# Pool-queue wait absorption around the MoE gather, scatter and overflow index copies

A Trainium2 kernel in raw Bass, reviewed for correctness before it was run.

## The reference

~~~python
import jax, jax.numpy as jnp
from jax import lax
import numpy as np
D_MODEL = 1024
BATCH = 1
SEQ = 512
DEPTH = 2
DEC_BATCH = 8
DEC_SEQ = 1
PAST_LEN = 1024
PAGE_SIZE = 128
SB_HEADS = 8
SB_HEAD_DIM = 64
D_SB = SB_HEADS * SB_HEAD_DIM
Q_BLOCK = 128
SB_BIAS_INIT = -7.0
POOL_WINDOWS = (2, 4, 8, 16)
N_POOL_GROUPS = len(POOL_WINDOWS)
D_POOL = D_MODEL // 2
POOL_GD = D_POOL // N_POOL_GROUPS
POOL_HIST = max(POOL_WINDOWS) - 1
D_CONV = D_MODEL
CONV_WIDTH = 31
CONV_HIST = CONV_WIDTH - 1
N_EXPERT_GROUPS = 4
EXPERTS_PER_GROUP = 4
N_EXPERTS = N_EXPERT_GROUPS * EXPERTS_PER_GROUP
TOP_K_IN_GROUP = 2
D_EXPERT = D_MODEL // 2
D_PLE = 256
N_AB_LAYERS = (DEPTH + 1) // 2
N_C_LAYERS = DEPTH // 2
EPS = 1e-6
kernel_name = 'stickbreak_pool_conformer_hmoe_decoder_step'
def rmsnorm(x, g):
    xf = x.astype(jnp.float32)
    y = xf * lax.rsqrt(jnp.mean(xf * xf, axis=-1, keepdims=True) + EPS)
    return (y * g.astype(jnp.float32)).astype(x.dtype)
def layernorm(x, g, b):
    xf = x.astype(jnp.float32)
    mu = jnp.mean(xf, axis=-1, keepdims=True)
    xc = xf - mu
    y = xc * lax.rsqrt(jnp.mean(xc * xc, axis=-1, keepdims=True) + EPS)
    return (y * g.astype(jnp.float32) + b.astype(jnp.float32)).astype(x.dtype)
def sb_block(q, k, v, bias, q_pos, k_pos):
    z = jnp.einsum('bqhd,bkhd->bhqk', q, k, preferred_element_type=jnp.float32) * (SB_HEAD_DIM ** -0.5)
    z = z + bias.astype(jnp.float32)[None, :, None, None]
    causal = (k_pos[None, :] < q_pos[:, None])[None, None]
    log_stay = jnp.where(causal, jax.nn.log_sigmoid(-z), 0.0)
    between = lax.cumsum(log_stay, axis=3, reverse=True) - log_stay
    weight = jnp.where(causal, jnp.exp(jax.nn.log_sigmoid(z) + between), 0.0)
    return jnp.einsum('bhqk,bkhd->bqhd', weight.astype(v.dtype), v)
def sb_attention(q, k, v, bias, pos0):
    b, tq, h, dh = q.shape
    tk = k.shape[1]
    k_pos = jnp.arange(tk)
    q_pos = pos0 + jnp.arange(tq)
    if tq <= Q_BLOCK:
        return sb_block(q, k, v, bias, q_pos, k_pos)
    nb = tq // Q_BLOCK
    qb = q.reshape(b, nb, Q_BLOCK, h, dh).transpose(1, 0, 2, 3, 4)
    pb = q_pos.reshape(nb, Q_BLOCK)
    ob = lax.map(lambda a: sb_block(a[0], k, v, bias, a[1], k_pos), (qb, pb))
    return ob.transpose(1, 0, 2, 3, 4).reshape(b, tq, h, dh)
def multiscale_pool(u, hist, pos0):
    t = u.shape[1]
    xp = jnp.concatenate([hist.astype(u.dtype), u], axis=1)
    xf = xp.astype(jnp.float32)
    cs = jnp.concatenate([jnp.zeros_like(xf[:, :1]), jnp.cumsum(xf, axis=1)], axis=1)
    pos = pos0 + jnp.arange(t)
    outs = []
    for g, w in enumerate(POOL_WINDOWS):
        c = slice(g * POOL_GD, (g + 1) * POOL_GD)
        s = cs[:, POOL_HIST + 1:POOL_HIST + 1 + t, c] - cs[:, POOL_HIST + 1 - w:POOL_HIST + 1 - w + t, c]
        cnt = jnp.minimum(pos + 1, w).astype(jnp.float32)
        outs.append(s / cnt[None, :, None])
    pooled = jnp.concatenate(outs, axis=-1) - u.astype(jnp.float32)
    return pooled.astype(u.dtype), xp[:, -POOL_HIST:]
def conformer_conv(h, hist, w_in, w_dw, b_dw, ln_g, ln_b, w_out):
    a, g = jnp.split(h @ w_in, 2, axis=-1)
    u = a * jax.nn.sigmoid(g)
    up = jnp.concatenate([hist.astype(u.dtype), u], axis=1)
    y = lax.conv_general_dilated(up, w_dw[:, None, :].astype(up.dtype), window_strides=(1,), padding='VALID',
                                 dimension_numbers=('NWC', 'WIO', 'NWC'), feature_group_count=D_CONV) + b_dw
    y = jax.nn.silu(layernorm(y, ln_g, ln_b))
    return y @ w_out, up[:, -CONV_HIST:]
def hier_moe(x, w_rg, b_rg, w_re, b_re, w_gate, w_up, w_down):
    shp = x.shape
    xf = x.reshape(-1, D_MODEL)
    n = xf.shape[0]
    g_logits = (xf @ w_rg + b_rg).astype(jnp.float32)
    g_prob = jax.nn.softmax(g_logits, axis=-1)
    _, g_idx = lax.top_k(g_logits, 1)
    p_group = jnp.take_along_axis(g_prob, g_idx, axis=-1)
    e_logits = (xf @ w_re + b_re).astype(jnp.float32).reshape(n, N_EXPERT_GROUPS, EXPERTS_PER_GROUP)
    e_in = jnp.take_along_axis(e_logits, g_idx[:, :, None], axis=1)[:, 0]
    e_val, e_idx = lax.top_k(e_in, TOP_K_IN_GROUP)
    w_sel = jax.nn.softmax(e_val, axis=-1) * p_group
    expert_id = g_idx * EXPERTS_PER_GROUP + e_idx
    combine = jnp.sum(jax.nn.one_hot(expert_id, N_EXPERTS, dtype=jnp.float32) * w_sel[..., None], axis=1).astype(x.dtype)
    y = jnp.zeros_like(xf)
    for e in range(N_EXPERTS):
        hid = jax.nn.silu(xf @ w_gate[e]) * (xf @ w_up[e])
        y = y + combine[:, e:e + 1] * (hid @ w_down[e])
    return y.reshape(shp)
def per_layer_embedding(h, p, w_ple, w_pg, b_pg, g_pg):
    gate = jax.nn.sigmoid((rmsnorm(h, g_pg) @ w_pg + b_pg).astype(jnp.float32))
    return h + (gate * (p @ w_ple).astype(jnp.float32)).astype(h.dtype)
def trunk(x, p, pos0, past_k, past_v, pool_hist, conv_hist, prm):
    b, t, _ = x.shape
    h = x
    new_k, new_v, new_pool, new_conv = [], [], [], []
    for i in range(DEPTH):
        hn = rmsnorm(h, prm['norm_mix'][i])
        li = i // 2
        if i % 2 == 0:
            proj = hn @ prm['w_in_ab'][li]
            q = proj[..., :D_SB].reshape(b, t, SB_HEADS, SB_HEAD_DIM)
            k = proj[..., D_SB:2 * D_SB].reshape(b, t, SB_HEADS, SB_HEAD_DIM)
            v = proj[..., 2 * D_SB:3 * D_SB].reshape(b, t, SB_HEADS, SB_HEAD_DIM)
            u = proj[..., 3 * D_SB:]
            k_all = jnp.concatenate([past_k[li].astype(k.dtype), k], axis=1)
            v_all = jnp.concatenate([past_v[li].astype(v.dtype), v], axis=1)
            o_sb = sb_attention(q, k_all, v_all, prm['sb_bias'][li], pos0).reshape(b, t, D_SB)
            pooled, pool_state = multiscale_pool(u, pool_hist[li], pos0)
            o_pool = jnp.einsum('btgc,gcd->btgd', pooled.reshape(b, t, N_POOL_GROUPS, POOL_GD),
                                prm['w_pool'][li]).reshape(b, t, D_POOL) * prm['pool_scale'][li]
            mix = jnp.concatenate([o_sb, o_pool], axis=-1) @ prm['w_out_ab'][li]
            new_k.append(k)
            new_v.append(v)
            new_pool.append(pool_state)
        else:
            mix, conv_state = conformer_conv(hn, conv_hist[li], prm['w_in_c'][li], prm['w_dw'][li], prm['b_dw'][li],
                                             prm['ln_g_c'][li], prm['ln_b_c'][li], prm['w_out_c'][li])
            new_conv.append(conv_state)
        h = h + mix
        h = h + hier_moe(rmsnorm(h, prm['norm_ffn'][i]), prm['w_rg'][i], prm['b_rg'][i], prm['w_re'][i], prm['b_re'][i],
                         prm['w_gate_e'][i], prm['w_up_e'][i], prm['w_down_e'][i])
        h = per_layer_embedding(h, p[i], prm['w_ple'][i], prm['w_ple_gate'][i], prm['b_ple_gate'][i], prm['g_ple_gate'][i])
    y = rmsnorm(h, prm['norm_final'])
    return y, jnp.stack(new_k), jnp.stack(new_v), jnp.stack(new_pool), jnp.stack(new_conv)
def setup_inputs(seed: int = 0) -> dict:
    key = jax.random.key(seed)
    ks = iter(jax.random.split(key, 48))
    def nrm(shape, scale=1.0):
        return jax.random.normal(next(ks), shape, jnp.float32) * scale
    n_pages = PAST_LEN // PAGE_SIZE
    n_used = DEC_BATCH * n_pages
    n_phys = n_used + n_used // 4
    page_table = jax.random.permutation(next(ks), n_phys)[:n_used].reshape(DEC_BATCH, n_pages).astype(jnp.int32)
    return {
        'x_prompt': nrm((BATCH, SEQ, D_MODEL)),
        'x_sample': nrm((DEC_BATCH, DEC_SEQ, D_MODEL)),
        'p_prompt': nrm((DEPTH, BATCH, SEQ, D_PLE)),
        'p_sample': nrm((DEPTH, DEC_BATCH, DEC_SEQ, D_PLE)),
        'cache_k': nrm((N_AB_LAYERS, n_phys, PAGE_SIZE, SB_HEADS, SB_HEAD_DIM)),
        'cache_v': nrm((N_AB_LAYERS, n_phys, PAGE_SIZE, SB_HEADS, SB_HEAD_DIM)),
        'state_pool': nrm((N_AB_LAYERS, DEC_BATCH, POOL_HIST, D_POOL)),
        'state_conv': nrm((N_C_LAYERS, DEC_BATCH, CONV_HIST, D_CONV), 0.5),
        'page_table': page_table,
        'norm_mix': 1.0 + nrm((DEPTH, D_MODEL), 0.02),
        'norm_ffn': 1.0 + nrm((DEPTH, D_MODEL), 0.02),
        'norm_final': 1.0 + nrm((D_MODEL,), 0.02),
        'w_in_ab': nrm((N_AB_LAYERS, D_MODEL, 3 * D_SB + D_POOL), D_MODEL ** -0.5),
        'sb_bias': SB_BIAS_INIT + nrm((N_AB_LAYERS, SB_HEADS), 0.5),
        'w_pool': nrm((N_AB_LAYERS, N_POOL_GROUPS, POOL_GD, POOL_GD), POOL_GD ** -0.5),
        'pool_scale': 1.0 + nrm((N_AB_LAYERS, D_POOL), 0.02),
        'w_out_ab': nrm((N_AB_LAYERS, D_SB + D_POOL, D_MODEL), (D_SB + D_POOL) ** -0.5),
        'w_in_c': nrm((N_C_LAYERS, D_MODEL, 2 * D_CONV), D_MODEL ** -0.5),
        'w_dw': nrm((N_C_LAYERS, CONV_WIDTH, D_CONV), CONV_WIDTH ** -0.5),
        'b_dw': nrm((N_C_LAYERS, D_CONV), 0.02),
        'ln_g_c': 1.0 + nrm((N_C_LAYERS, D_CONV), 0.02),
        'ln_b_c': nrm((N_C_LAYERS, D_CONV), 0.02),
        'w_out_c': nrm((N_C_LAYERS, D_CONV, D_MODEL), D_CONV ** -0.5),
        'w_rg': nrm((DEPTH, D_MODEL, N_EXPERT_GROUPS), D_MODEL ** -0.5),
        'b_rg': nrm((DEPTH, N_EXPERT_GROUPS), 0.01),
        'w_re': nrm((DEPTH, D_MODEL, N_EXPERTS), D_MODEL ** -0.5),
        'b_re': nrm((DEPTH, N_EXPERTS), 0.01),
        'w_gate_e': nrm((DEPTH, N_EXPERTS, D_MODEL, D_EXPERT), D_MODEL ** -0.5),
        'w_up_e': nrm((DEPTH, N_EXPERTS, D_MODEL, D_EXPERT), D_MODEL ** -0.5),
        'w_down_e': nrm((DEPTH, N_EXPERTS, D_EXPERT, D_MODEL), D_EXPERT ** -0.5),
        'w_ple': nrm((DEPTH, D_PLE, D_MODEL), D_PLE ** -0.5),
        'w_ple_gate': nrm((DEPTH, D_MODEL, D_MODEL), D_MODEL ** -0.5),
        'b_ple_gate': nrm((DEPTH, D_MODEL), 0.02),
        'g_ple_gate': 1.0 + nrm((DEPTH, D_MODEL), 0.02),
    }
def reference(x_prompt, x_sample, p_prompt, p_sample, cache_k, cache_v, state_pool, state_conv, page_table,
              norm_mix, norm_ffn, norm_final, w_in_ab, sb_bias, w_pool, pool_scale, w_out_ab,
              w_in_c, w_dw, b_dw, ln_g_c, ln_b_c, w_out_c,
              w_rg, b_rg, w_re, b_re, w_gate_e, w_up_e, w_down_e,
              w_ple, w_ple_gate, b_ple_gate, g_ple_gate):
    prm = dict(norm_mix=norm_mix, norm_ffn=norm_ffn, norm_final=norm_final, w_in_ab=w_in_ab, sb_bias=sb_bias,
               w_pool=w_pool, pool_scale=pool_scale, w_out_ab=w_out_ab, w_in_c=w_in_c, w_dw=w_dw, b_dw=b_dw,
               ln_g_c=ln_g_c, ln_b_c=ln_b_c, w_out_c=w_out_c, w_rg=w_rg, b_rg=b_rg, w_re=w_re, b_re=b_re,
               w_gate_e=w_gate_e, w_up_e=w_up_e, w_down_e=w_down_e, w_ple=w_ple, w_ple_gate=w_ple_gate,
               b_ple_gate=b_ple_gate, g_ple_gate=g_ple_gate)
    bp = x_prompt.shape[0]
    n_ab = w_in_ab.shape[0]
    n_c = w_in_c.shape[0]
    empty_kv = jnp.zeros((n_ab, bp, 0, SB_HEADS, SB_HEAD_DIM), x_prompt.dtype)
    zero_pool = jnp.zeros((n_ab, bp, POOL_HIST, D_POOL), x_prompt.dtype)
    zero_conv = jnp.zeros((n_c, bp, CONV_HIST, D_CONV), x_prompt.dtype)
    y_prompt, k_prompt, v_prompt, pool_prompt, conv_prompt = trunk(
        x_prompt, p_prompt, 0, empty_kv, empty_kv, zero_pool, zero_conv, prm)
    db, n_pages = page_table.shape
    past_len = n_pages * PAGE_SIZE
    past_k = cache_k[:, page_table].reshape(n_ab, db, past_len, SB_HEADS, SB_HEAD_DIM)
    past_v = cache_v[:, page_table].reshape(n_ab, db, past_len, SB_HEADS, SB_HEAD_DIM)
    y_sample, k_sample, v_sample, pool_sample, conv_sample = trunk(
        x_sample, p_sample, past_len, past_k, past_v, state_pool, state_conv, prm)
    return (y_prompt, y_sample, k_prompt, v_prompt, pool_prompt, conv_prompt, k_sample, v_sample, pool_sample, conv_sample)
_drawn_inputs = setup_inputs
def setup_inputs(seed=0):
    import zlib
    import numpy as np
    out = dict(_drawn_inputs(seed))
    spreads = {}
    factors = {'norm_final': 8.038,
     'sb_bias': 27.992,
     'ln_g_c': 3.764,
     'ln_b_c': 3.519,
     'b_rg': 4.049,
     'b_re': 5.4,
     'b_ple_gate': 23.265,
     'g_ple_gate': 22.88,
     'cache_k': 8.0,
     'cache_v': 8.0}
    for name, (base, spread) in spreads.items():
        noise = np.random.default_rng([zlib.crc32(name.encode()), seed]).standard_normal(out[name].shape)
        drawn = base * np.exp(spread * noise) if base else spread * noise
        out[name] = __import__('jax').numpy.asarray(drawn.astype(out[name].dtype))
    for name, factor in factors.items():
        out[name] = (out[name] * factor).astype(out[name].dtype)
    return out
~~~

## The kernel before

This version passed the check below.

Parts that the change does not touch are left out, as marked.

~~~python
from contextlib import ExitStack
import concourse.bass as bass
from concourse import mybir
ALU = mybir.AluOpType
ACT = mybir.ActivationFunctionType
F32 = mybir.dt.float32
I32 = mybir.dt.int32
AX = mybir.AxisListType.X
P = 128
D = 1024
KT = D // P
TP, TS = 512, 8
T = TP + TS
HALF = T // 2
RT, NRT = 104, 5
SBH, DH = 8, 64
PAGES, PAGE = 8, 128
N_PHYS = 80
DPOOL, PW = 512, (2, 4, 8, 16)
HIST = 15
CW, CHIST = 31, 30
NG, NPG = 4, 4
NE = NG * NPG
F = 512
FT = F // P
DPLE = 256
EPS = 1e-6
CAP = 128
BLK = 5
UNUSED = float(1 << 20)
RING = 6
PAD = 16
CPAD = 30
CONV_DVE = 5
MULT = 1.0 / D
G_MIX, G_FFN, G_FIN, B_DW, LN_G, LN_B, B_PG, G_PG, P_SC = 0, 16, 32, 40, 48, 56, 64, 80, 96
N_PRM = 100
# ... lines 38 to 52 left out
UNITS, FIRST_EXPERT = unit_plan()
UNIT = {u: n for n, u in enumerate(UNITS)}
# ... lines 55 to 76 left out
    order += [("v", i, "act") for i in range(3)] + [("u", m, "dve") for m in range(4)]
    order += [("qrow", 0, "act")] + [("krow", i, "dve") for i in range(3)] + [("urow", 0, "dve")]
    order += [("cs", 0, "dve"), ("vs", 0, "dve")]
    order += [("poolproj", m, "dve") for m in range(4)] + [("wout", m, "dve") for m in range(KT)]
    norm(1)
    moe(0)
    norm(2)
    ple(0)
    norm(3)
    order += [("chist", i, "dve") for i in range(2)]
    for m in range(KT):
        order += [("cg", m, "act"), ("ca", m, "dve")]
    order += [("crow", 0, "act"), ("csrow", 0, "act")]
    order += [("conv", m, "act") for m in range(CONV_DVE, KT)]
    order += [("mean", 0, "act"), ("var", 0, "act")]
    order += [("woutc", m, "dve") for m in range(KT)]
    norm(4)
    moe(1)
    norm(5)
    ple(1)
    norm(6)
    order += [("y", i, "act") for i in range(5)]
    jobs, drains = {}, {"act": 0, "dve": 0}
    for n, (name, i, engine) in enumerate(order):
        drains[engine] += 1
        jobs[(name, i)] = (n, engine, drains[engine])
    return jobs
JOBS = dense_plan()
BY_NUMBER = sorted(JOBS.values())
def decoder_step(nc, a, out):
    with ExitStack() as ctx:
        def sb(name, shape, dt=F32):
            return ctx.enter_context(nc.sbuf_tensor(name, shape, dt))
        def sem(name):
            return ctx.enter_context(nc.semaphore(name))
        x_rows = [nc.dram_tensor(f"x_rows{i}", (T, D), F32, kind="Internal").ap() for i in range(2)]
        y_rows = [nc.dram_tensor(f"y_rows{i}", (2 * T, D), F32, kind="Internal").ap() for i in range(2)]
        q_rows = nc.dram_tensor("q_rows", (TS, 512), F32, kind="Internal").ap()
        ps = ctx.enter_context(nc.psum_tensor("ps", [P, 8, 512], F32))
        ps_flat = ps[:].rearrange("p a b -> p (a b)")
        def slot(n):
            return ps[:, 2 * (n % 4):2 * (n % 4) + 2, :]
        hT = sb("hT", [P, KT, T])
        xnT = sb("xnT", [P, KT, T])
        ring = sb("ring", [P, RING, 4096])
        sq = sb("sq", [P, 2, 528])
        rms = sb("rms", [P, T])
        rstd = sb("rstd", [P, T])
        ident = sb("ident", [P, P])
        tri = sb("tri", [P, P])
        before = sb("before", [P, P])
        ones = sb("ones", [P, P])
        prm = sb("prm", [P, N_PRM])
        wdw = sb("wdw", [P, KT, CW])
        wpool = sb("wpool", [P, 4, P])
        eps = sb("eps", [P, 1])
        one = sb("one", [P, 1])
        sbb = sb("sbb", [P, SBH])
        cfix = sb("cfix", [P, 4, 16])
        tab_i = sb("tab_i", [P, 2, NE * BLK], I32)
        idx = sb("idx", [P, 2, 2], I32)
        spare = sb("spare", [P, 2], I32)
        flag = sb("flag", [1, 1], I32)
        wts = sb("wts", [RT, 2, NRT])
        pt = sb("pt", [1, TS * PAGES], I32)
        arena = sb("arena", [P, 16100])
        class Arena:
            def __init__(self, at=0):
                self.at = at
            def __call__(self, *shape, rows=P):
                size = 1
                for s in shape:
                    size *= s
                v = arena[0:rows, self.at:self.at + size]
                self.at += size
                assert self.at <= 16100, self.at
                if len(shape) == 2:
                    v = v.rearrange("p (a b) -> p a b", a=shape[0])
                if len(shape) == 3:
                    v = v.rearrange("p (a b c) -> p a b c", a=shape[0], b=shape[1])
                return v
        ar = Arena()
        x_tok = ar(4, D)
        x_smp = ar(D, rows=TS)
        prm_rows = ar(P, rows=N_PRM)
        dw_rows = ar(D, rows=CW)
        ar = Arena()
        qT = ar(4, T)
        kT = ar(4, T)
        v_tok = ar(NRT, 512)
        up = ar(4, PAD + T)
        spans = ar.at
        zs = ar(2, 1280)
        ex = ar(2, 1280)
        qbc = ar(2, 512)
        zz = ar(TS, PAGES, SBH)
        zl = ar(TS, PAGES, SBH)
        zr = qbc.rearrange("p a (b g h) -> p (a b) g h", b=TS, g=PAGES)[:, 0:TS]
        ar = Arena(spans)
        k_tok = ar(NRT, 512)
        q_row = ar(2, 512, rows=TS)
        u_row = ar(512, rows=HIST)
        hist_rows = ar(512, rows=TS * HIST)
        hist = ar(4, TS, HIST + 1)
        ar = Arena()
        xg = ar(2, D)
        xgT = ar(KT, CAP)
        sil = ar(F)
        hid = ar(F)
        hidT = ar(FT, CAP)
        yo = ar(2, D)
        xr = ar(2, D, rows=RT)
        wr = ar(KT, 20)
        br = ar(20, rows=RT)
        lg = ar(NRT, 20, rows=RT)
        rs = ar(40, NRT * 4, rows=RT)
        m1 = ar(NRT, NG, NPG, rows=RT)
        m2 = ar(NRT, NG, NPG, rows=RT)
        mt = ar(NRT, NG, NPG, rows=RT)
        cnt = ar(NRT, NE, rows=RT)
        sel_c = ar(10, CAP, rows=RT)
        sel_b = ar(10, NE * BLK, rows=RT)
        iot = ar(CAP, rows=RT)
# ... lines 200 to 353 left out
                for b in range(TS):
                    n = UNIT[(kind, b)]
                    free_wait(n)
                    dst = unit(n).rearrange("p (g c) -> p g c", g=PAGES)
                    for g in range(PAGES):
                        page = sp.value_load(pt[0:1, b * PAGES + g:b * PAGES + g + 1], min_val=0, max_val=N_PHYS - 1)
                        sp.dma_start(dst[:, g:g + 1, :],
                                     pages[bass.ds(page, 1)].rearrange("a s c -> s a c")
                                     ).then_inc(s_cland[n % RING], 16)
            load(UNIT[("w_out_ab", 0)])
            load(UNIT[("w_out_ab", 1)])
            for layer in range(2):
                if layer:
                    for u in (("w_in_c", 0), ("w_in_c", 2), ("w_in_c", 1), ("w_in_c", 3),
                              ("w_out_c", 0), ("w_out_c", 1)):
                        load(UNIT[u])
                u0 = FIRST_EXPERT[layer]
                gate, upw, down = (a[w][layer].rearrange("e (k p) c -> p (e k) c", p=P)
                                   for w in ("w_gate_e", "w_up_e", "w_down_e"))
                def expert_part(w, e, s):
                    k = w.shape[1] // NE
                    return ring[:, s, :].rearrange("p (k c) -> p k c", k=k), w[:, bass.ds(e * k, k), :]
                def expert_load(n, w, e):
                    sp.dma_start(*expert_part(w, e, n % RING)).then_inc(s_wland[n % RING], 16)
                def load_step(e):
                    n = u0 + 3 * e - 1
                    for i, (w, x) in enumerate(((gate, e), (upw, e), (down, e - 1))):
                        free_wait(n + i)
                        expert_load(n + i, w, x)
                def load_step_in_loop(e0, e):
                    n = u0 + 3 * e0 - 1
                    for i, (w, x, done) in enumerate(((gate, e, s_gf), (upw, e, s_uf), (down, e - 1, s_df))):
                        sp.wait_ge(done, NE * layer + x - 1)
                        expert_load(n + i, w, x)
                for n, w in ((u0, gate), (u0 + 1, upw)):
                    free_wait(n)
                    expert_load(n, w, 0)
                load_step(1)
                load_step(2)
                with sp.Fori(0, 6) as j:
                    load_step_in_loop(3, 2 * j + 3)
                    load_step_in_loop(4, 2 * j + 4)
                load_step(15)
                free_wait(u0 + 47)
                expert_load(u0 + 47, down, 15)
                sp.wait_ge(s_tab, 2 * layer + 2)
                more = sp.value_load(flag[0:1, 0:1], min_val=0, max_val=1)
                with sp.If(more > 0):
                    used_wait(sp, u0 + 47)
                    with sp.Fori(0, NE) as e:
                        sp.wait_ge(ov[layer]["eused"], e)
                        for s, w in enumerate((gate, upw, down)):
                            sp.dma_start(*expert_part(w, e, s)).then_inc(ov[layer]["land"], 16)
                    sp.wait_ge(ov[layer]["eused"], NE)
                for u in (("w_ple", layer), ("w_pg", layer, 0), ("w_pg", layer, 1)):
                    load(UNIT[u])
        @block.gpsimd
        def _(pool):
            steps = [0]
            last_token, last_result = pool.to_reg(T - 1), pool.to_reg(2 * T - 1)
            def take_wait():
                pool.tensor_copy(spare[:, 0:1], spare[:, 1:2])
            def link(ins):
                steps[0] += 1
                ins.then_inc(s_pool, 1)
                pool.wait_ge(s_pool, steps[0])
            for name, row in (("norm_mix", G_MIX), ("norm_ffn", G_FFN), ("b_ple_gate", B_PG), ("g_ple_gate", G_PG)):
                pool.dma_start(prm_rows[row:row + 16, :], a[name].rearrange("l (k p) -> (l k) p", p=P)).then_inc(s_in2, 16)
            pool.dma_start(prm_rows[G_FIN:G_FIN + 8, :], a["norm_final"].rearrange("(k p) -> k p", p=P)).then_inc(s_in2, 16)
            for name, row, n in (("b_dw", B_DW, 8), ("ln_g_c", LN_G, 8), ("ln_b_c", LN_B, 8), ("pool_scale", P_SC, 4)):
                pool.dma_start(prm_rows[row:row + n, :], a[name][0].rearrange("(k p) -> k p", p=P)).then_inc(s_in2, 16)
            pool.dma_start(dw_rows, a["w_dw"][0]).then_inc(s_in2, 16)
            pool.dma_start(sbb[:], a["sb_bias"][0].partition_broadcast(P)).then_inc(s_in2, 16)
            pool.dma_start(wpool[:], a["w_pool"][0].rearrange("g c d -> c g d")).then_inc(s_in2, 16)
            link(pool.memset(ones[:], 1.0))
            link(pool.memset(ident[:], 0.0))
            link(pool.affine_select(out=ident[:], in_=ident[:], compare_op=ALU.not_equal, fill=1.0, base=0,
                                    pattern=[[-1, P]], channel_multiplier=1))
            link(pool.affine_select(out=tri[:], in_=ones[:], compare_op=ALU.is_ge, fill=0.0, base=0,
                                    pattern=[[-1, P]], channel_multiplier=1))
            link(pool.affine_select(out=before[:], in_=ones[:], compare_op=ALU.is_gt, fill=0.0, base=0,
                                    pattern=[[1, P]], channel_multiplier=-1))
            link(pool.memset(eps[:], EPS))
            link(pool.memset(one[:], 1.0))
            link(pool.iota(cfix[:], [[0, 4], [1, 16]], base=1, channel_multiplier=0,
                           allow_small_or_imprecise_dtypes=True))
            link(pool.memset(spare[:], 0))
            pool.memset(idx[:], 0).then_inc(s_const, 1)
            stored(pool.dma_start(out["pool_sample"][0, :, 0:HIST - 1, :], a["state_pool"][0, :, 1:HIST, :]))
            stored(pool.dma_start(out["conv_sample"][0, :, 0:CHIST - 1, :], a["state_conv"][0, :, 1:CHIST, :]))
            pool.wait_ge(s_filled, JOBS[("x", 4)][0] + 1)
            pool.memset(up[:, :, 0:PAD], 0.0).then_inc(s_upz, 1)
            pool.dma_start(hist_rows, a["state_pool"][0].rearrange("b r c -> (b r) c")).then_inc(s_hist, 16)
            pool.wait_ge(s_drained["act"], JOBS[("qrow", 0)][2])
            pool.dma_start(q_rows, q_row[:, 0, :]).then_inc(s_qrow, 16)
            stored(pool.dma_start(out["pool_sample"][0, :, HIST - 1, :], q_row[:, 1, :]))
            stored(pool.dma_start(out["v_prompt"][0, 0].rearrange("(i p) h d -> p i (h d)", p=P), v_tok[:, 0:4, :]))
            stored(pool.dma_start(out["v_sample"][0, :, 0].rearrange("b h d -> b (h d)"), v_tok[0:TS, 4, :]))
            pool.wait_ge(s_drained["dve"], JOBS[("krow", 2)][2])
            stored(pool.dma_start(out["k_prompt"][0, 0].rearrange("(i p) h d -> p i (h d)", p=P), k_tok[:, 0:4, :]))
            stored(pool.dma_start(out["k_sample"][0, :, 0].rearrange("b h d -> b (h d)"), k_tok[0:TS, 4, :]))
            pool.wait_ge(s_drained["dve"], JOBS[("urow", 0)][2])
            stored(pool.dma_start(out["pool_prompt"][0, 0], u_row))
            pool.wait_ge(s_out, 16 * n_out[0])
            pool.wait_ge(s_qrow, 16)
            pool.sem_inc(s_stored, 1)
            def load_query(b):
                if b >= 2:
                    pool.wait_ge(s_kq, b - 1)
                pool.dma_start(qbc[:, b % 2, :], q_rows[b].partition_broadcast(P)).then_inc(s_qbc[b % 2], 16)
            diag_at = (0, 512, 1024, 896)
            def mask(buf):
                for n, at in enumerate(diag_at):
                    ins = pool.affine_select(out=buf[:, at:at + P], in_=buf[:, at:at + P], compare_op=ALU.is_gt,
                                             fill=0.0, base=0, pattern=[[1, P]], channel_multiplier=-1)
                return ins
            pool.wait_ge(s_pooled, 1)
            load_query(0)
            load_query(1)
            def mask_weights(h):
                pool.wait_ge(s_we, h + 1)
                mask(zs[:, h % 2, :]).then_inc(s_wm, 1)
            for h in range(SBH):
                pool.wait_ge(s_sp, h + 1)
                mask(ex[:, h % 2, :]).then_inc(s_spm, 1)
                if h:
                    mask_weights(h - 1)
                n = UNIT[("k", h)]
                unit_wait(pool, n)
                pool.wait_ge(s_qbc[h % 2], 16 * (h // 2 + 1))
                k_pages = unit(n).rearrange("p (g c) -> p g c", g=PAGES)
                pool.tensor_tensor(k_pages, k_pages, qbc[:, h % 2, :].unsqueeze(1).broadcast_to([P, PAGES, 512]),
                                   ALU.mult).then_inc(s_kq, 1)
                if h + 2 < TS:
                    load_query(h + 2)
            mask_weights(SBH - 1)
            for layer in range(2):
                routed = 2 * layer
                h_wait(pool, "wout" if layer == 0 else "woutc", KT - 1)
                pool.dma_start(wr[:, :, 0:NG], a["w_rg"][layer].rearrange("(k p) c -> p k c", p=P)).then_inc(s_rin, 16)
                pool.dma_start(wr[:, :, NG:20], a["w_re"][layer].rearrange("(k p) c -> p k c", p=P)).then_inc(s_rin, 16)
                pool.dma_start(br[:, 0:NG], a["b_rg"][layer].partition_broadcast(RT)).then_inc(s_rin, 16)
                pool.dma_start(br[:, NG:20], a["b_re"][layer].partition_broadcast(RT)).then_inc(s_rin, 16)
                kw = dict(channel_multiplier=0, allow_small_or_imprecise_dtypes=True)
                link(pool.iota(iot, [[1, CAP]], base=0, **kw))
                link(pool.iota(io16, [[1, NE]], base=0, **kw))
                link(pool.iota(prio, [[-1, NPG]], base=NPG, **kw))
                link(pool.iota(vals, [[T, 2], [RT, NRT]], base=1, channel_multiplier=1,
                               allow_small_or_imprecise_dtypes=True))
                pool.memset(xg, 0.0).then_inc(s_rc, 1)
                def gather(e, par):
                    pool.tensor_copy(idx[:, 0, par:par + 1], tab_i[:, 0, bass.ds(e * BLK, 1)]).then_inc(s_idx, 1)
                    pool.wait_ge(s_idx, NE * layer + e + 1)
                    take_wait()
                    pool.indirect_dma_start(xg[:, par, :], None, x_rows[layer],
                                            bass.IndirectOffsetOnAxis(ap=idx[:, 0, par:par + 1], axis=0),
                                            bounds_check=last_token, oob_is_err=False).then_inc(s_xg[par], 16)
                def scatter(e, par):
                    pool.tensor_copy(idx[:, 1, par:par + 1], tab_i[:, 1, bass.ds(e * BLK, 1)]).then_inc(s_idy, 1)
                    pool.wait_ge(s_idy, NE * layer + e + 1)
                    take_wait()
                    pool.indirect_dma_start(y_rows[layer],
                                            bass.IndirectOffsetOnAxis(ap=idx[:, 1, par:par + 1], axis=0),
                                            yo[:, par, :], None,
                                            bounds_check=last_result, oob_is_err=False).then_inc(s_ys[par], 16)
                pool.wait_ge(s_tab, routed + 1)
                for i in range(2):
                    pool.wait_ge(s_xr[i], 16 * ((3 if i == 0 else 2) * (layer + 1)))
                pool.wait_ge(s_rc, layer + 1)
                gather(0, 0)
                def expert_step(e0, j, last=False):
                    e = e0 + 2 * j
                    par = (e0 - 1) % 2
                    if not last and e0 != 0:
                        pool.wait_ge(s_xtf, NE * layer + e)
                        gather(e + 1, par)
                    pool.wait_ge(s_y, NE * layer + e)
                    if e0 > 2 or not isinstance(j, int):
                        pool.wait_ge(s_ys[par], 16 * (NE // 2 * layer + (e0 - 1) // 2) + 16 * j)
                    scatter(e - 1, par)
                gather(1, 1)
                pool.wait_ge(s_xtf, NE * layer + 1)
                gather(2, 0)
                pool.wait_ge(s_y, NE * layer + 1)
                scatter(0, 0)
                with pool.Fori(0, 6) as j:
                    expert_step(2, j)
                    expert_step(3, j)
                expert_step(14, 0)
                expert_step(15, 0, last=True)
                pool.wait_ge(s_y, NE * layer + NE)
                pool.wait_ge(s_ys[1], 16 * (NE // 2 * layer + 7))
                scatter(15, 1)
                for i in range(2):
                    pool.wait_ge(s_ys[i], 16 * NE // 2 * (layer + 1))
                pool.wait_ge(s_tab, routed + 2)
                more = pool.value_load(flag[0:1, 0:1], min_val=0, max_val=1)
                o = ov[layer]
                with pool.If(more > 0):
                    with pool.Fori(0, NE) as e:
                        for r in range(1, BLK):
                            n = 4 * e + (r - 1)
                            pool.wait_ge(o["ys"], 16 * n)
                            pool.tensor_copy(idx[:, :, 0:1], tab_i[:, :, bass.ds(e * BLK + r, 1)]).then_inc(o["idx"], 1)
                            pool.wait_ge(o["idx"], n + 1)
                            take_wait()
                            pool.indirect_dma_start(xg[:, 0, :], None, x_rows[layer],
                                                    bass.IndirectOffsetOnAxis(ap=idx[:, 0, 0:1], axis=0),
                                                    bounds_check=last_token, oob_is_err=False).then_inc(o["xg"], 16)
                            pool.wait_ge(o["y"], n + 1)
                            take_wait()
                            pool.indirect_dma_start(y_rows[layer],
                                                    bass.IndirectOffsetOnAxis(ap=idx[:, 1, 0:1], axis=0),
                                                    yo[:, 0, :], None,
                                                    bounds_check=last_result, oob_is_err=False).then_inc(o["ys"], 16)
                    pool.wait_ge(o["ys"], 16 * 4 * NE)
                for i in range(NRT):
                    pool.dma_start(yg[:, i, :].rearrange("p (k d) -> p k d", k=2),
                                   y_rows[layer].rearrange("(k t) d -> t k d", k=2)[i * RT:(i + 1) * RT]
                                   ).then_inc(s_yg[i], 16)
                pool.wait_ge(s_filled, JOBS[("combine", (layer, KT - 1))][0] + 1)
                pool.dma_start(p_tok, a["p_prompt"][layer, 0].rearrange("(i p) c -> p i c", p=P)).then_inc(s_pin[0], 16)
                pool.dma_start(p_smp, a["p_sample"][layer, :, 0, :]).then_inc(s_pin[1], 16)
                if layer == 0:
                    h_wait(pool, "ple0", KT - 1)
                    pool.memset(cu[:, :, 0:CPAD], 0.0).then_inc(s_cuz, 1)
                    hs = a["state_conv"][0].rearrange("(g b) r c -> g (b r) c", g=2)
                    for g in range(2):
                        pool.dma_start(ch_rows[:, g, :], hs[g]).then_inc(s_cin, 16)
                    pool.wait_ge(s_drained["act"], JOBS[("csrow", 0)][2])
                    stored(pool.dma_start(out["conv_prompt"][0, 0], c_row))
                    stored(pool.dma_start(out["conv_sample"][0, :, CHIST - 1, :], cs_row))
                    pool.wait_ge(s_out, 16 * n_out[0])
            for i in range(5):
                pool.wait_ge(s_drained["act"], JOBS[("y", i)][2])
                if i < 4:
                    pool.dma_start(out["y_prompt"][0, i * P:(i + 1) * P, :], y_tok[:, i % 2, :]).then_inc(s_yt[i % 2], 16)
                else:
                    pool.dma_start(out["y_sample"][:, 0, :], y_tok[0:TS, i % 2, :]).then_inc(s_yt[i % 2], 16)
            pool.wait_ge(s_yt[0], 16 * 3)
            pool.wait_ge(s_yt[1], 16 * 2)
        @block.scalar
        def _(act):
            steps = [0]
            def link(ins):
                steps[0] += 1
                ins.then_inc(s_act, 1)
                act.wait_ge(s_act, steps[0])
            def copy_out(name, i, dst, src_of):
                s = drain_wait(act, name, i)
                nc.scalar.activation(dst, src_of(s), ACT.Copy).then_inc(s_drained["act"], 1)
            def halves(s):
                return s[:, :, 0:HALF]
            def norm(i, upd):
                before_it = 7 * (i + (i > 3))
                for k in range(KT):
                    h_wait(act, upd, k)
                    if k >= 2:
                        act.wait_ge(s_squsd, before_it + k - 1)
                    nc.scalar.activation(sq[:, k % 2, 0:T], hT[:, k, :], ACT.Square).then_inc(s_sq, 1)
                s = drain_wait(act, "norm", i)
                nc.scalar.activation(rms[:].rearrange("p (a b) -> p a b", a=2), halves(s), ACT.Sqrt,
                                     bias=eps[:], scale=MULT).then_inc(s_drained["act"], 1)
            act.wait_ge(s_const, 1)
            norm(0, "x")
# ... lines 619 to 755 left out
        def _(dve):
# ... lines 757 to 806 left out
            for g, w in enumerate(PW):
                src, width = up[:, g, :], 1
                for level in range(g + 1):
                    dst = sq[:, level % 2, :]
                    at = 2 * width - 1
                    link(v.tensor_tensor(dst[:, at:528], src[:, at:528], src[:, at - width:528 - width], ALU.add))
                    src, width = dst, 2 * width
                link(v.tensor_tensor(src[:, PAD:PAD + 16], src[:, PAD:PAD + 16], cfix[:, g, :], ALU.mult))
                link(v.tensor_copy(hist[:, g, :, HIST], up[:, g, PAD + TP:PAD + T]))
                link(v.scalar_tensor_tensor(up[:, g, PAD:PAD + TP], src[:, PAD:PAD + TP], 1.0 / w,
                                            up[:, g, PAD:PAD + TP], ALU.mult, ALU.subtract))
                link(v.tensor_reduce(rstd[:, 8 * g:8 * g + 8], hist[:, g, :, HIST + 1 - w:], AX, ALU.add))
                link(v.scalar_tensor_tensor(up[:, g, PAD + TP:PAD + T], rstd[:, 8 * g:8 * g + 8], 1.0 / w,
                                            up[:, g, PAD + TP:PAD + T], ALU.mult, ALU.subtract))
# ... lines 821 to 823 left out
            def attend_front(h):
# ... lines 825 to 829 left out
                dve.wait_ge(s_ln, h + 1)
                v.scalar_tensor_tensor(eb, zb, 0.0, eb, ALU.max, ALU.add).then_inc(s_sp, 1)
            def attend_back(h):
                zb = zs[:, h % 2, :]
# ... lines 834 to 837 left out
                v.tensor_reduce(zz[:, h, :, :].rearrange("p g h -> p (g h)"),
                                unit(n).rearrange("p (g c) -> p g c", c=DH), AX, ALU.add).then_inc(s_kused, 1)
            def attend_out(p):
                dve.wait_ge(s_pv, 2 * p + 2)
# ... lines 842 to 853 left out
            link(v.scalar_tensor_tensor(by_head(zz), by_head(zz), DH ** -0.5,
                                        sbb[:].unsqueeze(1).broadcast_to([P, TS * PAGES, SBH]), ALU.mult, ALU.add))
            v.scalar_tensor_tensor(flat(zl), flat(zz), -1.0, flat(zz), ALU.mult, ALU.min).then_inc(s_za, 1)
            dve.wait_ge(s_zw, 1)
            link(v.scalar_tensor_tensor(flat(zl), flat(zz), 0.0, flat(zl), ALU.max, ALU.add))
            link(v.memset(zr[:, :, PAGES - 1, :], 0.0))
            for g in range(PAGES - 2, -1, -1):
                link(v.tensor_tensor(zr[:, :, g, :], zr[:, :, g + 1, :], zl[:, :, g + 1, :], ALU.add))
            dve.sem_inc(s_zv, 1)
            s = drain_wait(dve, "cs", 0)
# ... lines 864 to 874 left out
            def add_to_h(name, i, m):
                s = drain_wait(dve, name, i)
                v.tensor_tensor(two(hT[:, m, :]), two(hT[:, m, :]), halves(s), ALU.add).then_inc(s_drained["dve"], 1)
            for m in range(KT):
                add_to_h("wout", m, m)
            norm(1, "wout", G_FFN)
            for layer in range(2):
# ... lines 882 to 887 left out
                v.tensor_tensor(lg, s[0:RT, 0, 0:100].rearrange("p (i c) -> p i c", c=20),
                                br.unsqueeze(1).broadcast_to([RT, NRT, 20]), ALU.add).then_inc(s_drained["dve"], 1)
                dve.wait_ge(s_drained["dve"], JOBS[("logits", layer)][2])
                gl = lg[:, :, 0:NG]
# ... lines 892 to 903 left out
                for g in range(NG):
                    link(v.tensor_tensor(mt[:, :, g, :], lg[:, :, NG + 4 * g:NG + 4 * g + 4],
                                         b4(r20(3)[:, :, g]), ALU.mult))
                link(v.tensor_reduce(r20(5), mt.rearrange("p i g e -> p i e g"), AX, ALU.add))
                first_max(r20(5), r5(6), r20(7), r20(4))
                link(v.scalar_tensor_tensor(r20(8), r20(7), -3e38, r20(5), ALU.mult, ALU.add))
                first_max(r20(8), r5(10), r20(11), r20(4))
                v.tensor_tensor(rs[:, 1, 0:NRT], r5(10), r5(6), ALU.subtract).then_inc(s_ri, 1)
# ... lines 912 to 914 left out
                f16 = lambda t: t.rearrange("p i g e -> p i (g e)")
                v.tensor_tensor(cnt, f16(m1), f16(m2), ALU.add).then_inc(s_cnt, 1)
                s = drain_wait(dve, "rank", layer)
                rank = s[0:RT, 0, 0:80].rearrange("p (i c) -> p i c", c=NE)
                rk = lambda n: rs[:, n, 0:10].rearrange("p (k i) -> p k i", k=2)
                ten = lambda n: rs[:, n, 0:10]
                for k, mk in enumerate((m1, m2)):
                    link(v.tensor_tensor(f16(mt), f16(mk), rank, ALU.mult))
                    link(v.tensor_reduce(rk(12)[:, k, :], f16(mt), AX, ALU.add))
                    link(v.tensor_tensor(f16(mt), f16(mk), io16.unsqueeze(1).broadcast_to([RT, NRT, NE]), ALU.mult))
                    link(v.tensor_reduce(rk(13)[:, k, :], f16(mt), AX, ALU.add))
                dve.sem_inc(s_drained["dve"], 1)
                link(v.tensor_scalar(ten(14), ten(12), float(CAP), None, ALU.is_ge))
                for n in range(2, BLK):
                    link(v.scalar_tensor_tensor(ten(14), ten(12), float(n * CAP), ten(14), ALU.is_ge, ALU.add))
                link(v.scalar_tensor_tensor(ten(15), ten(14), -float(CAP), ten(12), ALU.mult, ALU.add))
                link(v.scalar_tensor_tensor(ten(16), ten(13), float(BLK), ten(14), ALU.mult, ALU.add))
                link(v.tensor_reduce(rs[:, 17, 0:1], ten(14), AX, ALU.add))
                vl = vals.rearrange("p k i -> p (k i)")
                for n in range(10):
# ... lines 935 to 938 left out
                dve.wait_ge(s_ro, 2 * layer + 2)
                link(v.tensor_reduce(r5(18), r20(0), AX, ALU.add))
                link(v.reciprocal(r5(18), r5(18)))
                link(v.tensor_scalar(r5(19), rs[:, 1, 0:NRT], 1.0, None, ALU.add))
                link(v.reciprocal(r5(19), r5(19)))
                link(v.tensor_tensor(wts[:, 0, :], r5(18), r5(19), ALU.mult))
                link(v.tensor_tensor(wts[:, 1, :], wts[:, 0, :], rs[:, 1, 0:NRT], ALU.mult))
                s = drain_wait(dve, "table", layer)
                link(v.tensor_scalar(tabf[:, 0, :], s[:, 0, 0:80], 0.0, UNUSED, ALU.is_equal, ALU.mult))
                link(v.scalar_tensor_tensor(tabf[:, 1, :], s[:, 0, 0:80], -1.0, tabf[:, 0, :], ALU.add, ALU.add))
                link(v.tensor_scalar(tabf[:, 2, :], tabf[:, 1, :], float(T), -float(T), ALU.is_ge, ALU.mult))
                link(v.tensor_tensor(tabf[:, 0, :], tabf[:, 1, :], tabf[:, 2, :], ALU.add))
                link(v.tensor_scalar(rs[0:1, 20, 0:1], s[0:1, 1, 0:1], 0.5, None, ALU.is_ge))
                link(v.tensor_copy(flag[:], rs[0:1, 20, 0:1]))
# ... lines 953 to 984 left out
                for i in range(NRT):
                    dve.wait_ge(s_yg[i], 16 * (layer + 1))
                    link(v.tensor_scalar(yg[:, i, 0:D], yg[:, i, 0:D], wts[:, 0, i:i + 1], None, ALU.mult))
                    v.scalar_tensor_tensor(yg[:, i, 0:D], yg[:, i, D:2 * D], wts[:, 1, i:i + 1], yg[:, i, 0:D],
                                           ALU.mult, ALU.add).then_inc(s_yc, 1)
                for d in range(KT):
                    s = drain_wait(dve, "combine", (layer, d))
                    v.tensor_tensor(hT[:, d, 0:416], hT[:, d, 0:416], s[:, 0, 0:416], ALU.add)
                    v.tensor_tensor(hT[:, d, 416:T], hT[:, d, 416:T], s[:, 1, 0:RT], ALU.add
                                    ).then_inc(s_drained["dve"], 1)
                norm(2 if layer == 0 else 5, f"moe{layer}", G_PG + 8 * layer)
                for m in range(KT):
# ... lines 997 to 1001 left out
                    dve.sem_inc(s_sig, 1)
                    v.tensor_tensor(hT[:, m, :], hT[:, m, :], gv[:, m % 2, :], ALU.add).then_inc(s_h, 1)
                if layer:
                    break
# ... lines 1006 to 1026 left out
                for m in range(KT):
                    link(v.tensor_tensor(cprod.rearrange("p (b r) -> p b r", b=TS),
                                         chs[:, m, :].rearrange("p (b r) -> p b r", b=TS),
                                         wdw[:, m, :].unsqueeze(1).broadcast_to([P, TS, CW]), ALU.mult))
                    link(v.tensor_reduce(acc[:, m, TP:T], cprod.rearrange("p (b r) -> p b r", b=TS), AX, ALU.add))
                    link(v.tensor_scalar(acc[:, m, TP:T], acc[:, m, TP:T], prm[:, B_DW + m:B_DW + m + 1], None, ALU.add))
                for m in range(CONV_DVE):
                    link(v.tensor_scalar(acc[:, m, 0:TP], cu[:, m, 0:TP], wdw[:, m, 0:1],
                                         prm[:, B_DW + m:B_DW + m + 1], ALU.mult, ALU.add))
                    for c in range(1, CW):
                        link(v.scalar_tensor_tensor(acc[:, m, 0:TP], cu[:, m, c:c + TP], wdw[:, m, c:c + 1],
                                                    acc[:, m, 0:TP], ALU.mult, ALU.add))
                dve.sem_inc(s_acc, 1)
                dve.wait_ge(s_drained["act"], JOBS[("mean", 0)][2])
# ... lines 1041 to 1415 left out
_INS = ['x_prompt', 'x_sample', 'p_prompt', 'p_sample', 'cache_k', 'cache_v', 'state_pool', 'state_conv', 'page_table',
# ... lines 1417 to 1419 left out
_OUTS = [('y_prompt', (1, 512, 1024)), ('y_sample', (8, 1, 1024)), ('k_prompt', (1, 1, 512, 8, 64)),
# ... lines 1421 to 1423 left out
def kernel(**inputs):
# ... lines 1425 to 1430 left out
    for name in _INS:
        x = _np.ascontiguousarray(inputs[name])
        arrays[f"in_{name}"] = x
        a[name] = nc.dram_tensor(f"in_{name}", x.shape, _mybir.dt.from_np(x.dtype), kind="ExternalInput").ap()
    for name, shape in _OUTS:
        out[name] = nc.dram_tensor(f"out_{name}", shape, _mybir.dt.float32, kind="ExternalOutput").ap()
# ... lines 1437 to 1440 left out
~~~

## The change

The Pool engine uses a small throwaway instruction, `take_wait`, to absorb pending semaphore waits before an indirect DMA. This version also runs it before each copy that picks an expert's index column out of `tab_i` at a register-held offset, so that the copy itself carries no wait. The throwaway becomes an fp32 `tensor_tensor` add on a scratch tile, and the scratch changes from int32 to fp32 to match. The routing, index tables, DMAs and semaphore counts stay as they were.

~~~diff
--- before.py
+++ after.py
@@ -134,9 +134,9 @@
         sbb = sb("sbb", [P, SBH])
         cfix = sb("cfix", [P, 4, 16])
         tab_i = sb("tab_i", [P, 2, NE * BLK], I32)
         idx = sb("idx", [P, 2, 2], I32)
-        spare = sb("spare", [P, 2], I32)
+        spare = sb("spare", [P, 2])
         flag = sb("flag", [1, 1], I32)
         wts = sb("wts", [RT, 2, NRT])
         pt = sb("pt", [1, TS * PAGES], I32)
         arena = sb("arena", [P, 16100])
@@ -411,9 +411,9 @@
         def _(pool):
             steps = [0]
             last_token, last_result = pool.to_reg(T - 1), pool.to_reg(2 * T - 1)
             def take_wait():
-                pool.tensor_copy(spare[:, 0:1], spare[:, 1:2])
+                pool.tensor_tensor(spare[:, 0:1], spare[:, 1:2], spare[:, 1:2], ALU.add)
             def link(ins):
                 steps[0] += 1
                 ins.then_inc(s_pool, 1)
                 pool.wait_ge(s_pool, steps[0])
@@ -501,15 +501,17 @@
                 link(pool.iota(vals, [[T, 2], [RT, NRT]], base=1, channel_multiplier=1,
                                allow_small_or_imprecise_dtypes=True))
                 pool.memset(xg, 0.0).then_inc(s_rc, 1)
                 def gather(e, par):
+                    take_wait()
                     pool.tensor_copy(idx[:, 0, par:par + 1], tab_i[:, 0, bass.ds(e * BLK, 1)]).then_inc(s_idx, 1)
                     pool.wait_ge(s_idx, NE * layer + e + 1)
                     take_wait()
                     pool.indirect_dma_start(xg[:, par, :], None, x_rows[layer],
                                             bass.IndirectOffsetOnAxis(ap=idx[:, 0, par:par + 1], axis=0),
                                             bounds_check=last_token, oob_is_err=False).then_inc(s_xg[par], 16)
                 def scatter(e, par):
+                    take_wait()
                     pool.tensor_copy(idx[:, 1, par:par + 1], tab_i[:, 1, bass.ds(e * BLK, 1)]).then_inc(s_idy, 1)
                     pool.wait_ge(s_idy, NE * layer + e + 1)
                     take_wait()
                     pool.indirect_dma_start(y_rows[layer],
@@ -553,8 +555,9 @@
                     with pool.Fori(0, NE) as e:
                         for r in range(1, BLK):
                             n = 4 * e + (r - 1)
                             pool.wait_ge(o["ys"], 16 * n)
+                            take_wait()
                             pool.tensor_copy(idx[:, :, 0:1], tab_i[:, :, bass.ds(e * BLK + r, 1)]).then_inc(o["idx"], 1)
                             pool.wait_ge(o["idx"], n + 1)
                             take_wait()
                             pool.indirect_dma_start(xg[:, 0, :], None, x_rows[layer],
~~~

## The check

The check is the build for the chip, then a run in the instruction-level simulator with its race detector on. The run must end, and the outputs must be finite and agree with the reference within bounds. The ways it can end:

A. it passes
B. a data race: two accesses to the same memory (SBUF, PSUM or DRAM) that nothing orders, a PSUM bank conflict among them
C. a semaphore race: a wait that different increments can meet, or an increment or clear that is not ordered with a wait and can change what the wait sees
D. deadlock or hang: instructions wait on each other for ever, whether the build finds the cycle, the simulator stops, or the run times out
E. NaN or inf turns up in an output or on the way
F. wrong values: finite, but they differ from the reference by more than the check allows
G. a read of memory that was never written or still holds another tile's data, or an access out of bounds
H. the build refuses the kernel: no space, an operand or instruction that the hardware rules do not allow, or a check of the builder such as low-precision accumulation
I. the chip stops the program with an error

## The review, before the run

**Scratch `spare`, the least trusted place.** `take_wait` reads `spare[:, 1:2]` and writes `spare[:, 0:1]`. In the code shown, only the Pool queue touches this tile.

- Initialisation: `link(pool.memset(spare[:], 0))` covers both columns and is waited on, so every read is of written bytes. As fp32 the value is 0.0, and 0.0 + 0.0 stays 0.0, so no NaN arises.
- Read against write: the columns are disjoint, so no `take_wait` reads what another wrote. The same-engine read-after-write hazard that the Trainium skill measures on its Vector engine page does not occur here.
- Write against write: this is what the change alters. Before, two successive `take_wait` calls in the expert pipeline always had an index copy and `pool.wait_ge(s_idx, ...)` or `s_idy` between them. Now `gather(0, 0)` ends with `take_wait`, then the DMA. `gather(1, 1)` opens with `take_wait` at once, with no wait on Pool completion between the two writes of `spare[:, 0:1]`. The same pairing occurs from gather to scatter in every `expert_step` that gathers.
- Both writes come from one in-order engine and cover the same 128 partitions. By the skill's GPSIMD reference, core k handles partitions 16k to 16k+15 of every instruction and takes instructions in turn, so no core overtakes itself on its own bytes. Nobody reads the column. A detector that demands a semaphore even for same-engine write-after-write would report it. The visible code neither relies on nor rules out that leniency, because almost every chain uses `link`.

**Ordering of the index copies.** The waits on `s_tab`, `s_xr`, `s_rc`, `s_xtf`, `s_y` and `s_ys` precede the new `take_wait` in Pool program order, and the copy follows it on the same queue. The copy therefore still starts after those waits. The copy still carries `then_inc(s_idx, 1)` or `s_idy`, and the second `take_wait` and the DMA still follow the wait on that increment.

**Semaphore counts.** `take_wait` increments nothing.
- Gathers per layer: 0, 1 and 2 before the loop, 3 to 14 from six trips of two steps, and 15 in `expert_step(14, 0)`. That is 16 increments against `NE * layer + e + 1`.
- Scatters per layer: 0, then 1 to 12 in the loop, then 13, 14 and 15. That is 16 as well.
- The overflow block's `o["idx"]`, `o["xg"]`, `o["y"]` and `o["ys"]` are unchanged.
- No wait was moved or added, so no new cycle between engines can form.

**Reuse of `idx`, `xg`, `yo`.** Reuse of `idx[:, 0, par]` is still guarded by `s_xtf`, which comes after the gather DMA landed. Reuse of `idx[:, 1, par]` is guarded by the `s_ys[par]` wait. Both waits still precede the copy.

**Overflow block.** The new `take_wait` follows `pool.wait_ge(o["ys"], 16 * n)`. A block with routing near 1040 / 16 = 65 tokens per expert against `CAP = 128` is unlikely to run at all.

**Build rules.** Pool already runs `pool.tensor_tensor(k_pages, ...)` in fp32. The new operands are `[128, 1]`, fp32 throughout and in SBUF, and `ALU.add` is an ordinary op. `spare` keeps its 8 bytes per partition, so allocation does not move. The dtype change does not reach `idx`, `tab_i` or `flag`, which stay int32.

**Numerics.** No value computed by the kernel depends on `spare`, so the outputs should match the previous version.

The one open suspicion is the unsynchronised rewrite of `spare[:, 0:1]`. It is harmless on an in-order engine, and most likely accepted.

A 68%, B 20%, C 2%, D 3%, E 1%, F 1%, G 1%, H 3%, I 1%
Forecast: A

## The result

The version failed with a data race.

~~~text
RaceCondition: Single-core race (core 0)
WRITE(spare) without proper synchronization with prior op WRITE(spare) which is Pool instruction #130, but this WRITE is only synchronized with Pool instructions through #129.
Prior Instruction I-2339 :  PL TensorTensor wait:S[s_idx]>=1 out=[dt.float32@spare_set:[[2, 128], [1, 1]]] in=[dt.float32@spare_set+1:[[2, 128], [1, 1]], dt.float32@spare_set+1:[[2, 128], [1, 1]]] op=AluOpType.add 
Current Instruction I-2341 :  PL TensorTensor out=[dt.float32@spare_set:[[2, 128], [1, 1]]] in=[dt.float32@spare_set+1:[[2, 128], [1, 1]], dt.float32@spare_set+1:[[2, 128], [1, 1]]] op=AluOpType.add 
~~~

## The repair

A later version passed the same check. Against the failing version:

~~~diff
--- before.py
+++ after.py
@@ -129,19 +129,18 @@
         prm = sb("prm", [P, N_PRM])
         wdw = sb("wdw", [P, KT, CW])
         wpool = sb("wpool", [P, 4, P])
         eps = sb("eps", [P, 1])
         one = sb("one", [P, 1])
         sbb = sb("sbb", [P, SBH])
         cfix = sb("cfix", [P, 4, 16])
         tab_i = sb("tab_i", [P, 2, NE * BLK], I32)
         idx = sb("idx", [P, 2, 2], I32)
-        spare = sb("spare", [P, 2])
         flag = sb("flag", [1, 1], I32)
         wts = sb("wts", [RT, 2, NRT])
         pt = sb("pt", [1, TS * PAGES], I32)
         arena = sb("arena", [P, 16100])
         class Arena:
             def __init__(self, at=0):
                 self.at = at
             def __call__(self, *shape, rows=P):
                 size = 1
@@ -406,19 +405,19 @@
                             sp.dma_start(*expert_part(w, e, s)).then_inc(ov[layer]["land"], 16)
                     sp.wait_ge(ov[layer]["eused"], NE)
                 for u in (("w_ple", layer), ("w_pg", layer, 0), ("w_pg", layer, 1)):
                     load(UNIT[u])
         @block.gpsimd
         def _(pool):
             steps = [0]
             last_token, last_result = pool.to_reg(T - 1), pool.to_reg(2 * T - 1)
             def take_wait():
-                pool.tensor_tensor(spare[:, 0:1], spare[:, 1:2], spare[:, 1:2], ALU.add)
+                pool.wait_ge(s_const, 1)
             def link(ins):
                 steps[0] += 1
                 ins.then_inc(s_pool, 1)
                 pool.wait_ge(s_pool, steps[0])
             for name, row in (("norm_mix", G_MIX), ("norm_ffn", G_FFN), ("b_ple_gate", B_PG), ("g_ple_gate", G_PG)):
                 pool.dma_start(prm_rows[row:row + 16, :], a[name].rearrange("l (k p) -> (l k) p", p=P)).then_inc(s_in2, 16)
             pool.dma_start(prm_rows[G_FIN:G_FIN + 8, :], a["norm_final"].rearrange("(k p) -> k p", p=P)).then_inc(s_in2, 16)
             for name, row, n in (("b_dw", B_DW, 8), ("ln_g_c", LN_G, 8), ("ln_b_c", LN_B, 8), ("pool_scale", P_SC, 4)):
                 pool.dma_start(prm_rows[row:row + n, :], a[name][0].rearrange("(k p) -> k p", p=P)).then_inc(s_in2, 16)
@@ -431,19 +430,18 @@
                                     pattern=[[-1, P]], channel_multiplier=1))
             link(pool.affine_select(out=tri[:], in_=ones[:], compare_op=ALU.is_ge, fill=0.0, base=0,
                                     pattern=[[-1, P]], channel_multiplier=1))
             link(pool.affine_select(out=before[:], in_=ones[:], compare_op=ALU.is_gt, fill=0.0, base=0,
                                     pattern=[[1, P]], channel_multiplier=-1))
             link(pool.memset(eps[:], EPS))
             link(pool.memset(one[:], 1.0))
             link(pool.iota(cfix[:], [[0, 4], [1, 16]], base=1, channel_multiplier=0,
                            allow_small_or_imprecise_dtypes=True))
-            link(pool.memset(spare[:], 0))
             pool.memset(idx[:], 0).then_inc(s_const, 1)
             stored(pool.dma_start(out["pool_sample"][0, :, 0:HIST - 1, :], a["state_pool"][0, :, 1:HIST, :]))
             stored(pool.dma_start(out["conv_sample"][0, :, 0:CHIST - 1, :], a["state_conv"][0, :, 1:CHIST, :]))
             pool.wait_ge(s_filled, JOBS[("x", 4)][0] + 1)
             pool.memset(up[:, :, 0:PAD], 0.0).then_inc(s_upz, 1)
             pool.dma_start(hist_rows, a["state_pool"][0].rearrange("b r c -> (b r) c")).then_inc(s_hist, 16)
             pool.wait_ge(s_drained["act"], JOBS[("qrow", 0)][2])
             pool.dma_start(q_rows, q_row[:, 0, :]).then_inc(s_qrow, 16)
             stored(pool.dma_start(out["pool_sample"][0, :, HIST - 1, :], q_row[:, 1, :]))
~~~

## Which parts matter

Each of these was run through the same check:

- only the part of the repair at lines 415 to 415 (from `pool.tensor_tensor(spare[:, 0:1], spare[:, 1:2], spare[:, 1:2], ALU.ad`) of the failing version: passed the check
- only the part of the repair at lines 440 to 440 (from `link(pool.memset(spare[:], 0))`) of the failing version: read memory that it had not written, or went out of bounds ("RuntimeError: Attempt to read data for sbuf tensor spare (id: 25) accessed memory that's uninitialized")

## Why

The fault is two writes of the same scratch column from the Pool engine with no completion wait between them. `take_wait` writes `spare[:, 0:1]` and increments no semaphore. The change adds a call at the head of `gather`, `scatter` and the overflow step.

The message can be placed in the code. The prior instruction is a `TensorTensor` with `wait:S[s_idx]>=1`. The gather wait is `pool.wait_ge(s_idx, NE * layer + e + 1)`, which equals 1 only for layer 0, expert 0. So the prior instruction is the second `take_wait` inside `gather(0, 0)`. In code order the indirect DMA comes next, then `gather(1, 1)`, whose first act is the new `take_wait`. The current instruction is a `TensorTensor` that shows no wait, which fits that call.

The numbers agree:

- The copy that increments `s_idx` comes just before the prior `take_wait`. If it is Pool instruction #129, the wait for `s_idx>=1` proves Pool work complete through #129.
- The prior `take_wait` is #130 by the message, and nothing has waited for it.
- The new `take_wait` writes the same column while synchronized only through #129, which is the message's complaint.

Inside one gather the two `take_wait` writes are ordered, because the second follows the wait on a copy issued after the first.

The version before the change had the same unsignalled writes and passed. There each gather or scatter ran its index copy, waited for that copy's `s_idx` or `s_idy`, and only then called `take_wait`. A later Pool instruction had been waited for, so the previous scratch write was covered. The added call sits ahead of that copy and its wait. The same gap opens wherever one gather or scatter follows another without some other wait that reaches the earlier scratch write. Only one report is printed, so the other pairs are not shown.

The line of the repair that removes the fault is the body of `take_wait`, now `pool.wait_ge(s_const, 1)`. It writes no memory, so no scratch write is left to race. Run alone, this part passed. It removes the conflicting accesses and does not hide them from the detector. In the code shown, `s_const` is raised once, by `pool.memset(idx[:], 0).then_inc(s_const, 1)`, earlier on the same queue, so the wait can always be met.

Removing `link(pool.memset(spare[:], 0))` is not a cure. Run alone, it made `take_wait` read unwritten bytes: "accessed memory that's uninitialized". With the body changed, that memset and the allocation of `spare` are only dead code.

The change of `spare` to fp32 and the swap of `tensor_copy` for `tensor_tensor` do not enter the ordering argument. The old copy wrote the same column, so the added calls should race with it too (not run). Going back to one `take_wait` per gather and scatter while keeping the fp32 add should also clear this report (not run).

The evidence does not show that the overflow block, which in the failing version calls `take_wait` three times per step under `pool.If(more > 0)`, ran in the check. Nor does it show whether the wait-only `take_wait` has the same effect on the following instruction as the throwaway instruction had. It shows only that the check passes.

## On a chip

Probably only the checker objects: both writes put 0.0 into `spare[:, 0:1]`, which no instruction reads, and the repair could delete `spare` altogether. The skill's GPSIMD reference has each core take its own 16 partitions of successive instructions in turn, and its measured hazard is a read of what another core wrote, which does not occur here. This rests on the code and that page; nothing was run on a chip.

## The review in hindsight

The review found the fault and chose another letter. It named the pair exactly: "`gather(1, 1)` opens with `take_wait` at once, with no wait on Pool completion between the two writes of `spare[:, 0:1]`". It also said why the earlier version was covered.

The step that went wrong is "It is harmless on an in-order engine, and most likely accepted." An argument about the chip was used to predict the race detector, and leniency toward same-engine write-after-write was assumed. The review dismissed the code's evidence with "The visible code neither relies on nor rules out that leniency, because almost every chain uses `link`."

That evidence pointed the other way. `link` makes Pool wait on its own semaphore after each step, which is needless if program order counts. Outside the overflow block, the unlinked neighbours in the visible Pool code write disjoint bytes: the four `affine_select` calls in `mask` cover separate 128-column ranges. The earlier `take_wait` calls in the expert pipeline each followed a Pool completion wait. The review cited no passing pair of overlapping, unlinked Pool writes, so B deserved the larger share.

## What to carry to other kernels

When a helper that writes scratch memory is called from a new place, find for each call the last completion wait on that engine and check that it covers the helper's previous write. Here the detector reported a write-after-write within the Pool engine although nothing reads the bytes, so "in-order engine" does not close the question. If the helper's data is never used, a bare wait in its place removes the scratch write, and here that passed. A wait for an increment that the engine is already ordered after orders nothing new, so check separately that no ordering rested on the helper and that the wait still does the helper's job.
